# Two-layer feed-forward and differential-attention trunk with split float32 matmuls

A Trainium2 kernel in Tile, and a series of changes to it. Each change is traced through the code, then its result is given.

The kernel runs two layers over 256 tokens, each an `ffn`, a `mixer` and a second `ffn`, and each of these ends in a `Norm`. `stream` brings a weight chunk by DMA into a `raw` tile; ScalarE copies it into an F32R `hi` tile, VectorE puts the remainder into `lo`, and TensorE forms the products hi·hi, lo·hi and hi·lo in PSUM. `gemm_a2` produces transposed activations, while `gemm_b`, `gemm_b2` and `gemm_first` produce token rows. Short jobs such as attention heads, transposes and the spatial gate are generators that `beside` queues and `beat` advances between matmuls. TensorE keeps the order of the code under `manual_schedule`; the other engines may be reordered, and semaphores and slot releases order everything that shares a tile.

## The inputs

The reference program's inputs, by name, type and shape:

~~~text
x: float32 [1, 256, 1024]
w_in: float32 [2, 1024, 7168]
gate_b: float32 [2, 2, 1024]
sgu_ln_g: float32 [2, 1024]
sgu_ln_b: float32 [2, 1024]
sgu_w: float32 [2, 8, 128, 128]
sgu_b: float32 [2, 8, 128]
lam: float32 [2, 4, 64]
diff_ln_g: float32 [2, 128]
w_branch: float32 [2, 2, 1024, 1024]
w_out: float32 [2, 1024, 1024]
ffn_w1: float32 [2, 2, 1024, 2816]
ffn_w3: float32 [2, 2, 1024, 2816]
ffn_w2: float32 [2, 2, 2816, 1024]
ln_g: float32 [2, 3, 1024]
ln_b: float32 [2, 3, 1024]
~~~

## The kernel

This version passes the check below.

~~~python
import math
from contextlib import ExitStack, contextmanager, nullcontext
import numpy as np
import concourse.bass as bass
import concourse.tile as tile
from concourse import mybir
from concourse._compat import with_exitstack
from concourse.masks import make_causal_mask, make_identity
F32 = mybir.dt.float32
F32R = mybir.dt.float32r
BF16 = mybir.dt.bfloat16
I32 = mybir.dt.int32
AF = mybir.ActivationFunctionType
ALU = mybir.AluOpType
AX = mybir.AxisListType
P = 128
D = 1024
T = 256
NT = T // P
KT = D // P
DEPTH = 2
DFF = 2816
FT = DFF // P
FB = 4
HEADS = 8
HD = 64
GROUPS = 8
ALPHA = (2.0 * DEPTH) ** 0.25
EPS = 1e-5
CH = 2048
HC = CH // 2
NEG = -1e30
ROPE_THETA = 10000.0
STEP = 1000
WARM = 37
BIG = 3e38
RAW, HL = 4, 4
RSQRT_START = -554050368.0
def lambda_init(layer):
    return 0.8 - 0.6 * math.exp(-0.3 * layer)
@with_exitstack
def trunk(ctx, tc, x, xT, w13a, w13b, w2, wb, wqk, wa, wbr, wo, gateb, sgug, sgub, sguwT, sgubias, lam, diffg,
          lng, lnb, lngT, lnbT, cosT, sinT, out):
    nc = tc.nc
    V, A, G, PE = nc.vector, nc.scalar, nc.gpsimd, nc.tensor
    ctx.enter_context(tc.manual_schedule(engines={mybir.EngineType.PE}))
    const = ctx.enter_context(tc.tile_pool(name="const", bufs=1))
    raw_pool = ctx.enter_context(tc.tile_pool(name="raw", bufs=RAW))
    hi_pool = ctx.enter_context(tc.tile_pool(name="hi", bufs=HL))
    lo_pool = ctx.enter_context(tc.tile_pool(name="lo", bufs=HL))
    xs = ctx.enter_context(tc.tile_pool(name="xs", bufs=2))
    act = ctx.enter_context(tc.tile_pool(name="act", bufs=31))
    res = ctx.enter_context(tc.tile_pool(name="res", bufs=2))
    tmp = ctx.enter_context(tc.tile_pool(name="tmp", bufs=2))
    small = ctx.enter_context(tc.tile_pool(name="small", bufs=3))
    psum = ctx.enter_context(tc.tile_pool(name="psum", bufs=4, space=bass.MemoryType.PSUM))
    serial = [0]
    def name(s):
        serial[0] += 1
        return f"{s}_{serial[0]}"
    def banks():
        return psum.tile([P, 2, 512], F32, tag="main", name=name("bank"), bufs=2)
    def side_bank():
        return psum.tile([P, 512], F32, tag="side", name=name("sbank"))
    def slots(s, n, dtype=F32):
        return [act.tile([P, 512], dtype, tag="slot", name=name(s)) for _ in range((n + 1) // 2)]
    def view(tiles, per=2):
        return lambda k: tiles[k // per][:, (k % per) * T : (k % per + 1) * T]
    def both(k):
        return x_cat[k // 4][:, k % 4]
    def parts(f):
        return (lambda k: f(k)[:, :T]), (lambda k: f(k)[:, T:])
    def t512(s, n=2):
        return tmp.tile([P, 512], F32, tag="main", name=name(s), bufs=n)
    def s512(s, n=4):
        return tmp.tile([P, 512], F32, tag="side", name=name(s), bufs=n)
    def sm(s, n, dtype=F32, bufs=2):
        return small.tile([P, n], dtype, tag=f"{s}{n}", name=name(s), bufs=bufs)
    chunk = [0]
    def step():
        chunk[0] += 1
        tc.cur_priority = chunk[0] * STEP
    tc.cur_priority = 0
    @contextmanager
    def soon():
        was = tc.cur_priority
        tc.cur_priority = max(0, was - 2 * STEP)
        yield
        tc.cur_priority = was
    clock = [0.0]
    tasks = []
    def beat(w):
        clock[0] += w
        for task in list(tasks):
            if task[0] <= clock[0]:
                turn(task)
    def turn(task):
        try:
            task[0] = clock[0] + next(task[1])
        except StopIteration:
            tasks.remove(task)
    def beside(task, delay):
        tasks.append([clock[0] + delay, task])
    def finish_tasks():
        while tasks:
            for task in list(tasks):
                turn(task)
    latest, added, emptied, silu, turned_by = [None, None], [None], [None], [None], [None]
    def behind(ins):
        return tc.issue_after(ins) if ins is not None else nullcontext()
    def stream(src, width=CH, sub=CH, lent=False, after=(None, None)):
        step()
        raw = raw_pool.tile([P, CH], F32, tag="raw", name=name("raw"))
        nc.sync.dma_start(raw[:, :width], src)
        out = []
        for o in range(0, width, HC):
            if lent:
                hi, lo = ([act.tile([P, 512], F32R, tag="slot", name=name(n)) for _ in range(2)] for n in ("lhi", "llo"))
                at = [(hi[j], lo[j]) for j in range(2)]
            else:
                if o == 0:
                    full = [p.tile([P, CH], F32R, tag=n, name=name("w" + n)) for p, n in ((hi_pool, "hi"), (lo_pool, "lo"))]
                hi, lo = (v[:, o : o + HC] for v in full)
                if sub == CH:
                    at = [[v[:, :width] for v in full]][o:]
                else:
                    at = [(hi[:, p : p + sub], lo[:, p : p + sub]) for p in range(0, HC, sub)]
            for p, (h, w) in zip(range(0, HC, sub), at):
                r = raw[:, o + p : min(o + p + sub, width)]
                with behind(latest[0]):
                    A.activation(h, r, AF.Copy)
                with behind(after[o // HC] or latest[1]):
                    V.tensor_tensor(out=w, in0=r, in1=h.bitcast(F32), op=ALU.subtract)
            out.append((hi, lo))
        return out
    def split(hi, lo, src):
        a = A.activation(hi, src, AF.Copy)
        return a.ins, V.tensor_tensor(out=lo, in0=src, in1=hi.bitcast(F32), op=ALU.subtract).ins
    def rsqrt(v, eps):
        ve, y = sm("ve", 1), sm("yi", 1, I32)
        V.tensor_scalar(out=ve, in0=v, scalar1=eps, scalar2=None, op0=ALU.add)
        V.tensor_scalar(out=y, in0=ve.bitcast(I32), scalar1=-0.5, scalar2=RSQRT_START, op0=ALU.mult, op1=ALU.add)
        y = y.bitcast(F32)
        for e in (-26 / 27, -8 / 9, -2 / 3):
            a, z = sm("nwa", 1), sm("nwy", 1)
            V.tensor_scalar(out=a, in0=y, scalar1=y, scalar2=ve, op0=ALU.mult, op1=ALU.mult)
            V.tensor_scalar(out=z, in0=a, scalar1=3.0 * 2.0 ** e, scalar2=y, op0=ALU.subtract, op1=ALU.mult)
            y = z
        return y
    def rsqrt4(v, scale):
        ve, y = sm("ve", 4), sm("yi", 4, I32)
        G.tensor_scalar(out=ve, in0=v, scalar1=scale, scalar2=None, op0=ALU.mult)
        G.tensor_scalar(out=y, in0=ve.bitcast(I32), scalar1=-0.5, scalar2=RSQRT_START, op0=ALU.mult, op1=ALU.add)
        y = y.bitcast(F32)
        for e in (-26 / 27, -8 / 9, -2 / 3):
            a, z = sm("nwa", 4), sm("nwy", 4)
            G.tensor_tensor(out=a, in0=y, in1=y, op=ALU.mult)
            G.tensor_tensor(out=a, in0=a, in1=ve, op=ALU.mult)
            G.tensor_scalar(out=a, in0=a, scalar1=3.0 * 2.0 ** e, scalar2=None, op0=ALU.subtract)
            G.tensor_tensor(out=z, in0=a, in1=y, op=ALU.mult)
            y = z
        return y
    def three(ps, xh, xl, w_hi, w_lo, start, stop):
        for n, (w, xx) in enumerate([(w_hi, xh), (w_lo, xh), (w_hi, xl)]):
            PE.matmul(ps, xx, w, start=start and n == 0, stop=stop and n == 2)
    def gemm_a2(srcs, xc, zs, rs=lambda: s512("r"), scale=1.0):
        b, got = [], []
        for src in srcs:
            got += stream(src)
            b.append(banks())
            for j, (hi, _) in enumerate(got[-2:]):
                for k in range(KT):
                    PE.matmul(b[-1][:, j], hi[:, k * P : (k + 1) * P], xc(k), start=k == 0, stop=False)
                beat(0.65)
        for n, ps in enumerate(b):
            r, z = rs(), zs(n)
            for j, (_, lo) in enumerate(got[2 * n : 2 * n + 2]):
                for k in range(KT):
                    PE.matmul(ps[:, j, :T], lo[:, k * P : (k + 1) * P], xc(k)[:, :T], start=False, stop=k == KT - 1)
                if j == 0:
                    beat(0.35)
            r2, z2 = (v.rearrange("p (j t) -> p j t", j=2) for v in (r, z))
            emptied[0] = A.activation(r2, ps[:, :, T:], AF.Copy, scale=scale).ins
            if scale == 1.0:
                a = V.tensor_tensor(out=z2, in0=ps[:, :, :T], in1=r2, op=ALU.add)
            else:
                a = V.scalar_tensor_tensor(out=z2, in0=ps[:, :, :T], scalar=scale, in1=r2, op0=ALU.mult, op1=ALU.add)
            added[0] = a.ins
            beat(0.35)
            yield n, z
    def rows_b(ps, t, k0, piece, xh, xl, kts, c0=0, n=512):
        hi, lo = piece
        for j in range(2):
            k, o = k0 + j, j * 512 + c0
            wh, wl = (w[j][:, c0 : c0 + n] if isinstance(w, list) else w[:, o : o + n] for w in (hi, lo))
            three(ps[:, :n], xh(k)[:, t * P : (t + 1) * P], xl(k)[:, t * P : (t + 1) * P], wh, wl,
                  k == 0, k == kts - 1)
        beat(n / 1024)
    def gemm_b(src, kts, xh, xl, done, tail=4, last=()):
        b = banks()
        blocks = [[(b[:, 0], 0, 512)]]
        if last:
            b2 = banks()
            blocks.append([((b, b2)[c > 0][:, 1], c, n) for c, n in last])
        else:
            blocks.append([(b[:, 1], 0, 512)])
        held = []
        for c in range(0, kts, 4):
            nk = min(4, kts - c)
            for i, piece in enumerate(stream(src[:, c * 512 : (c + nk) * 512], nk * 512)):
                k = c + 2 * i
                if k >= kts - tail:
                    held.append((k, piece))
                    continue
                for t in range(NT):
                    for ps, o, n in blocks[t]:
                        rows_b(ps, t, k, piece, xh, xl, kts, o, n)
        for t in range(NT):
            for ps, o, n in blocks[t]:
                for k, piece in held:
                    rows_b(ps, t, k, piece, xh, xl, kts, o, n)
                done(t, ps[:, :n], o, n)
    def gemm_b2(srcs, xh, xl, done, norm=None):
        lent, after = [False] * 4, [(None, None)] * 4
        if norm:
            lent = [True, True, False, False]
            after[1:3] = (None, norm.ends[0]), (norm.ends[0], norm.ends[0])
        ps = [[b[:, m] for m in range(2)] for b in (banks() for _ in range(NT))]
        got = [[None] * 4 for _ in range(2)]
        for t in range(NT):
            for c in range(2):
                if norm:
                    norm.ready(t, c)
                    after[3] = [norm.xlo.get((0, 1))] * 2
                for m in range(2):
                    n = 2 * c + m
                    if t == 0:
                        got[m][2 * c : 2 * c + 2] = stream(srcs[m][:, c * CH : (c + 1) * CH], sub=512, lent=lent[n],
                                                           after=after[n])
                    for i in range(2 * c, 2 * c + 2):
                        rows_b(ps[t][m], t, 2 * i, got[m][i], xh, xl, KT)
            with behind(latest[0] if t == 0 else None):
                done(t, ps[t])
    def gemm_first(srcs, done):
        step()
        ps = [[b[:, m] for m in range(2)] for b in (banks() for _ in range(NT))]
        raw = [[raw_pool.tile([P, CH], F32, tag="raw", name=name("raw")) for _ in range(2)] for _ in range(2)]
        for k0, nk in ((0, 1), (1, 1), (2, 1), (3, 1), (4, 2), (6, 2)):
            xr = slots("xraw", 2)[0][:, : nk * T]
            nc.sync.dma_start(xr, xT[:, k0 * T : (k0 + nk) * T])
            c, k = k0 // 4, k0 % 4
            if nk == 2 or k % 2 == 0:
                w = [p.tile([P, CH], F32R, tag=n, name=name("w" + n)) for p, n in ((hi_pool, "hi"), (lo_pool, "lo"))]
                w = [[v[:, m * HC : (m + 1) * HC] for v in w] for m in range(2)]
            for m in range(2):
                (A if k0 + m == 0 else nc.sync).dma_start(raw[c][m][:, k * 512 : (k + nk) * 512],
                                                          srcs[m][:, k0 * 512 : (k0 + nk) * 512])
            x = x_cat[c][:, k : k + nk]
            split(x[:, :, :T], x[:, :, T:], xr.rearrange("p (k t) -> p k t", k=nk))
            ws = [[[v[:, (k + j) % 2 * 512 : (k + j) % 2 * 512 + 512] for v in w[m]] for m in range(2)]
                  for j in range(nk)]
            for j in range(nk):
                for m in range(2):
                    split(*ws[j][m], raw[c][m][:, (k + j) * 512 : (k + j + 1) * 512])
            end = k0 + nk == KT
            for ts in ((0,), (1,)) if end else ((0, 1),):
                for j in range(nk):
                    for m in range(2):
                        hi, lo = ws[j][m]
                        for y, o in ((hi, 0), (hi, T), (lo, 0)):
                            for t in ts:
                                PE.matmul(ps[t][m], x[:, j, o + t * P : o + (t + 1) * P], y,
                                          start=k0 + j == 0 and o == 0 and y is hi,
                                          stop=k0 + j == KT - 1 and y is lo)
                        beat(0.25 * len(ts))
                if end:
                    done(ts[0], ps[ts[0]])
    warm = const.tile([P, P], BF16, name="warm")
    V.memset(warm, 0.0)
    A.activation(sm("first", 1), warm[:, :1], AF.Silu)
    b = side_bank()
    for _ in range(WARM):
        PE.matmul(b[:, :P], warm, warm, start=True, stop=True)
    x_cat = [xs.tile([P, 4, 512], F32R, tag="x", name=name("x")) for _ in range(2)]
    ident = const.tile([P, P], F32, name="ident")
    make_identity(nc, ident)
    mask = const.tile([P, T], F32, name="mask")
    cos_t = const.tile([P, T], F32, name="cos_t")
    sin_t = const.tile([P, T], F32, name="sin_t")
    dgs = const.tile([P, DEPTH], F32, name="dgs")
    gbh = const.tile([P, DEPTH, 2, KT], F32, name="gbh")
    ln_g, ln_b = (const.tile([P, DEPTH, 3, KT], F32, name=n) for n in ("ln_g", "ln_b"))
    neg_lam = []
    x_tok = [res.tile([P, D], F32, tag="y", name=name("xtok")) for _ in range(NT)]
    def setup(after):
        G.memset(mask[:, :P], 0.0)
        make_causal_mask(nc, mask[:, P:], NEG)
        lam_t = s512("lam").rearrange("p (l f d) -> p l f d", l=DEPTH, f=4)
        for dst, src in ((x_tok[0], x[:P, :]), (x_tok[1], x[P:, :]), (cos_t, cosT), (sin_t, sinT), (dgs, diffg),
                         (gbh, gateb), (ln_g, lngT), (ln_b, lnbT), (lam_t, lam.partition_broadcast(P))):
            first = dst
            while len(first.shape) > 2:
                first = first[:, 0]
            V.tensor_copy(first[:, :1], after)
            G.dma_start(dst, src)
        yield 12
        with behind(added[0]):
            V.tensor_scalar(out=gbh, in0=gbh, scalar1=0.5, scalar2=None, op0=ALU.mult)
        pr = s512("lampr").rearrange("p (l f d) -> p l f d", l=DEPTH, f=4)[:, :, :2]
        for j in range(2):
            with behind(added[0]):
                V.tensor_tensor(out=pr[:, :, j], in0=lam_t[:, :, 2 * j], in1=lam_t[:, :, 2 * j + 1], op=ALU.mult)
        ls = const.tile([P, DEPTH, 2], F32, name="ls")
        V.tensor_reduce(out=ls, in_=pr, op=ALU.add, axis=AX.X)
        A.activation(ls, ls, AF.Exp)
        for l in range(DEPTH):
            nl = const.tile([P, 1], F32, name=f"neg_lam{l}")
            V.tensor_scalar(out=nl, in0=ls[:, l, 1:2], scalar1=ls[:, l, 0:1], scalar2=-lambda_init(l),
                            op0=ALU.subtract, op1=ALU.add)
            neg_lam.append(nl)
            with behind(added[0]):
                V.tensor_scalar(out=dgs[:, l : l + 1], in0=dgs[:, l : l + 1], scalar1=1.0 - lambda_init(l),
                                scalar2=None, op0=ALU.mult)
    def bc_load(src, after):
        t = res.tile([P, D], F32, tag="bc", name=name("bc"), bufs=2)
        V.tensor_copy(t[:, :1], after)
        G.dma_start(t, src.partition_broadcast(P))
        return t
    class Norm:
        def __init__(self, l, i, scale, eps, after, last=False):
            self.scale, self.eps, self.last, self.done = scale, eps, last, set()
            self.ends, self.xlo = [None] * NT, {}
            self.gT, self.bT = (v[:, l, i] for v in (ln_g, ln_b))
            self.y = x_tok
            self.group = 256 if last else 512
            self.st = [sm("st", D // self.group * 6, bufs=2) for _ in range(NT)]
            self.g, self.b = bc_load(lng[l, i], after), bc_load(lnb[l, i], after)
            if last:
                A.activation(self.g, self.g, AF.Copy, scale=-0.5)
                self.minus = s512("minus")
                A.activation(self.minus[:, :P], ident, AF.Copy, scale=-1.0)
                self.eps_t = self.minus[:, 2 * P : 2 * P + 1]
                V.memset(self.eps_t, eps)
                with behind(silu[0]):
                    A.activation(sm("first", 1), mask[:, :1], AF.Sqrt)
            else:
                self.x = [xs.tile([P, 4, 512], F32R, tag="x", name=name("x")) for _ in range(2)]
        def part(self, t, c, ps):
            s = slice(c, c + ps.shape[1])
            with behind(self.xlo.get((0, 0))):
                V.scalar_tensor_tensor(out=self.y[t][:, s], in0=self.y[t][:, s], scalar=self.scale, in1=ps,
                                       op0=ALU.mult, op1=ALU.add)
            for o in range(s.start, s.stop, self.group):
                g = o // self.group * 6
                V.bn_stats(out=self.st[t][:, g : g + 6], in_=self.y[t][:, o : o + self.group])
            if self.last and t == NT - 1 and s.stop < D:
                V.tensor_tensor(out=self.y[t][:, s], in0=self.y[t][:, s], in1=self.g[:, s], op=ALU.mult)
        def finish(self, t, waits):
            y = self.y[t]
            mv = sm("mv", 2)
            V.bn_aggr(out=mv, in_=self.st[t])
            if not self.last:
                r = rsqrt(mv[:, 1:2], self.eps)
                for s in (slice(0, 512), slice(512, D)):
                    self.ends[t] = V.tensor_scalar(out=y[:, s], in0=y[:, s], scalar1=mv[:, 0:1], scalar2=r,
                                                   op0=ALU.subtract, op1=ALU.mult).ins
                beside(self.turned(t, waits), 0)
                return
            cuts = [slice(*c) for c in ((768, D), (0, 512), (512, 768))]
            ve, sd, r, a = (sm(n, 1) for n in ("ve", "nwy", "nwa", "nwy"))
            G.tensor_scalar(out=ve, in0=mv[:, 1:2], scalar1=self.eps, scalar2=None, op0=ALU.add)
            A.activation(sd, mv[:, 1:2], AF.Sqrt, bias=self.eps_t)
            rows = [y[:, s] for s in cuts]
            if t == NT - 1:
                rows[1:] = [side_bank()[:, : s.stop - s.start] for s in cuts[1:]]
                for b, s in zip(rows[1:], cuts[1:]):
                    PE.matmul(b, ident, y[:, s], start=True, stop=False)
                diag = self.minus[:, P : 2 * P]
                A.activation(diag, self.minus[:, :P], AF.Copy, scale=mv[:, 0:1])
                for b, s in zip(rows[1:], cuts[1:]):
                    PE.matmul(b, diag, self.g[:, s], start=False, stop=True)
            for s in cuts[: 1 if t == NT - 1 else 3]:
                V.scalar_tensor_tensor(out=y[:, s], in0=y[:, s], scalar=mv[:, 0:1], in1=self.g[:, s],
                                       op0=ALU.subtract, op1=ALU.mult)
            V.reciprocal(out=r, in_=sd)
            V.tensor_scalar(out=a, in0=r, scalar1=r, scalar2=ve, op0=ALU.mult, op1=ALU.mult)
            V.tensor_scalar(out=r, in0=a, scalar1=3.0, scalar2=r, op0=ALU.subtract, op1=ALU.mult)
            for n, (s, v) in enumerate(zip(cuts, rows)):
                V.scalar_tensor_tensor(out=y[:, s], in0=v, scalar=r, in1=self.b[:, s], op0=ALU.mult, op1=ALU.add)
                (nc.sync, A)[n % 2].dma_start(out[t * P : (t + 1) * P, s], y[:, s])
        def turned(self, t, waits):
            for h in range(2):
                yield waits[h]
                self.turn(t, h)
            yield 8
            with behind(self.xlo[1, 1]):
                for v, op in ((self.g, ALU.mult), (self.b, ALU.add)):
                    V.tensor_tensor(out=self.y[t], in0=self.y[t], in1=v, op=op)
        def ready(self, t, h):
            assert (t, h) in self.done, (t, h)
        def turn(self, t, h):
            self.done.add((t, h))
            b = side_bank()
            for k in range(4):
                PE.transpose(b[:, k * P : (k + 1) * P], self.y[t][:, h * 512 + k * P : h * 512 + (k + 1) * P], ident)
            xf = s512("xf")
            hi, lo = (self.x[h][:, :, o + t * P : o + (t + 1) * P] for o in (0, T))
            with soon():
                for k in range(4):
                    s, f = slice(k * P, (k + 1) * P), slice(h * 4 + k, h * 4 + k + 1)
                    A.activation(xf[:, s], b[:, s], AF.Identity, scale=self.gT[:, f], bias=self.bT[:, f])
                with behind((None, self.ends[1])[h] if t == 0 else None):
                    last = split(hi, lo, xf.rearrange("p (k t) -> p k t", k=4))
            self.xlo[t, h] = last[1]
            if (t, h) == (1, 1):
                latest[:] = last
        def close(self):
            nonlocal x_cat
            if not self.last:
                x_cat = self.x
            return self
    def ffn(l, f, i, norm, last=False):
        xh, xl = parts(both)
        h_hi = [act.tile([P, 512], F32R, tag="slot", name=name("hhi")) for _ in range(FT // 2)]
        h_lo = [act.tile([P, 512], F32R, tag="slot", name=name("hlo")) for _ in range(FT // 2)]
        hh, hl = view(h_hi), view(h_lo)
        def front(t, ps):
            s = t512("silu")
            A.activation(s, ps[0], AF.Silu)
            V.tensor_tensor(out=s, in0=s, in1=ps[1], op=ALU.mult)
            beside(turned(t, s), 2)
        def turned(t, s):
            b = side_bank()
            for k in range(FB):
                PE.transpose(b[:, k * P : (k + 1) * P], s[:, k * P : (k + 1) * P], ident)
            b4 = b.rearrange("p (k t) -> p k t", k=4)
            for j in range(2):
                hi = h_hi[j].rearrange("p (k t) -> p k t", k=2)[:, :, t * P : (t + 1) * P]
                lo = h_lo[j].rearrange("p (k t) -> p k t", k=2)[:, :, t * P : (t + 1) * P]
                split(hi, lo, b4[:, 2 * j : 2 * j + 2])
            yield 0
        if norm is None:
            gemm_first([w13b[l, f, 0], w13b[l, f, 1]], front)
        else:
            gemm_b2([w13b[l, f, 0], w13b[l, f, 1]], xh, xl, front, norm=norm)
        for j in range(FB, FT, 2):
            z = tmp.tile([P, 2, 2, T], F32, tag="pair", name=name("z"), bufs=1)
            for _ in gemm_a2([w13a[l, f, j - FB + m] for m in range(2)], both, lambda m: z[:, m].rearrange("p j t -> p (j t)")):
                pass
            s = z[:, :, 0]
            silu[0] = A.activation(s, s, AF.Silu).ins
            V.tensor_tensor(out=s, in0=s, in1=z[:, :, 1], op=ALU.mult)
            split(*(v[j // 2].rearrange("p (k t) -> p k t", k=2) for v in (h_hi, h_lo)), s)
            s = z[:, 0, 0]
            if norm is None and j == FB:
                beside(setup(s[:, :1]), 0)
        ln = Norm(l, i, 2.0 * ALPHA, 4.0 * EPS, s[:, :1], last)
        gemm_b(w2[l, f, 0], FT, hh, hl, lambda t, p, c, n: ln.part(t, 0, p))
        def done(t, p, c, n):
            ln.part(t, 512 + c, p)
            if c + n == 512:
                ln.finish(t, ((2, 1.5), (2, 1))[t])
        gemm_b(w2[l, f, 1], FT, hh, hl, done, tail=14, last=((0, 256), (256, 256)) if last else ())
        return ln.close()
    def mixer(l, i, norm):
        xh, xl = parts(both)
        V_, VAL_ = 0, 1
        U_, GA_, GB_ = 0, 1, 2
        val = [act.tile([P, 2, 512], F32, tag="val", name=name("val"), bufs=2) for _ in range(NT)]
        def got_val(t, ps):
            for h in range(2):
                A.activation(val[t][:, h], ps[h], AF.Copy)
        gemm_b2([wb[l, VAL_, 0], wb[l, VAL_, 1]], xh, xl, got_val, norm=norm)
        hb = slots("hb", 2 * KT, F32R)
        def rope(src, scale, last=False):
            (_, z), = gemm_a2([src], both, lambda m: slots("z", 2)[0], lambda: t512("r"), scale)
            sw, r = t512("swap"), slots("qk", 2)[0]
            for q in range(4):
                o, i = q * 32, (q ^ 1) * 32
                nc.sync.dma_start(sw[o : o + 32, :], z[i : i + 32, :])
            r3, z3, s3 = (v.rearrange("p (j t) -> p j t", j=2) for v in (r, z, sw))
            c, s = (v.unsqueeze(1).to_broadcast([P, 2, T]) for v in (cos_t, sin_t))
            V.tensor_tensor(out=r3, in0=z3, in1=c, op=ALU.mult)
            turned_by[0] = G.tensor_tensor(out=s3, in0=s3, in1=s, op=ALU.mult).ins
            def rest():
                with behind(None if last else added[0]):
                    V.tensor_tensor(out=r, in0=r, in1=sw, op=ALU.add)
                yield 0
            beside(rest(), 1.25 if last else 1.55)
            return r
        def attend(hp, qT, kT):
            mx, sums = sm("mx", 8), sm("sums", 8)
            c4 = sm("c", 4)
            rc = sm("rc", 4)
            def rows(z, m, j, o, n):
                return z[m * HD : (m + 1) * HD, j * T + o : j * T + o + n]
            def exps(t):
                nk = (t + 1) * P
                banks = [side_bank() for _ in range(2)]
                for j in range(2):
                    for m in range(2):
                        PE.matmul(banks[m][:, j * nk : (j + 1) * nk], rows(qT, m, j, t * P, P), rows(kT, m, j, 0, nk),
                                  start=True, stop=True)
                pp = []
                for m in range(2):
                    o = m * 4 + t * 2
                    p = s512("pp", 4)[:, : 2 * nk]
                    for j in range(2):
                        s, a = slice(j * nk, (j + 1) * nk), slice(o + j, o + j + 1)
                        V.tensor_tensor_reduce(out=p[:, s], in0=banks[m][:, s], in1=mask[:, T - nk :], scale=-1.0,
                                               scalar=BIG, op0=ALU.add, op1=ALU.min, accum_out=mx[:, a])
                        A.activation(p[:, s], p[:, s], AF.Exp, bias=mx[:, a], scale=-1.0, accum_out=sums[:, a])
                    pp.append(p)
                return pp
            def less(t, pp):
                nk = (t + 1) * P
                for j in range(2):
                    s = slice(j * nk, (j + 1) * nk)
                    V.scalar_tensor_tensor(out=pp[0][:, s], in0=pp[1][:, s], scalar=c4[:, t * 2 + j : t * 2 + j + 1],
                                            in1=pp[0][:, s], op0=ALU.mult, op1=ALU.add)
                return pp[0]
            second = exps(1)
            yield 0.6
            first = exps(0)
            V.reciprocal(out=rc, in_=sums[:, 4:])
            V.scalar_tensor_tensor(out=c4, in0=rc, scalar=neg_lam[l], in1=sums[:, :4], op0=ALU.mult, op1=ALU.mult)
            second, first = less(1, second), less(0, first)
            yield 2.6
            b = side_bank()
            for j in range(2):
                for c in range(2):
                    o = (j * 2 + c) * P
                    PE.transpose(b[:, o : o + P], second[:, o : o + P], ident)
            aT1 = slots("aT", 2)[0]
            A.activation(aT1, b, AF.Copy)
            b = side_bank()
            for j in range(2):
                PE.transpose(b[:, j * P : (j + 1) * P], first[:, j * P : (j + 1) * P], ident)
            aT0 = slots("aT", 2)[0][:, :T]
            A.activation(aT0, b[:, :T], AF.Copy)
            yield 2.3
            b = side_bank()
            for j in range(2):
                h = hp * 2 + j
                v = [val[c][:, h // 4, (h % 4) * P : (h % 4 + 1) * P] for c in range(2)]
                PE.matmul(b[:, j * P : (j + 1) * P], aT0[:, j * P : (j + 1) * P], v[0], start=True, stop=True)
                for c in range(2):
                    PE.matmul(b[:, T + j * P : T + (j + 1) * P], aT1[:, (j * 2 + c) * P : (j * 2 + c + 1) * P],
                               v[c], start=c == 0, stop=c == 1)
            on = slots("on", 2)[0]
            A.activation(on, b, AF.Copy)
            ss, s2 = sm("ss", 4), sm("s2", 4)
            A.activation(s2, sums[:, :4], AF.Square, scale=(2 * HD * EPS) ** 0.5)
            for q in range(4):
                s = slice(q * P, (q + 1) * P)
                A.activation(b[:, s], b[:, s], AF.Square, accum_out=ss[:, q : q + 1])
            yield 2
            with behind(turned_by[0]):
                G.tensor_tensor(out=ss, in0=s2, in1=ss, op=ALU.add)
            r = rsqrt4(ss, 1.0 / (2 * HD))
            yield 2
            for q in range(4):
                s = slice(q * P, (q + 1) * P)
                with behind(emptied[0]):
                    A.activation(on[:, s], on[:, s], AF.Copy, scale=r[:, q : q + 1])
            yield 0.9
            b = side_bank()
            for j in range(2):
                for t in range(NT):
                    PE.transpose(b[:, j * T + t * P : j * T + (t + 1) * P], on[:, (t * 2 + j) * P : (t * 2 + j + 1) * P],
                                  ident)
            dl = dgs[:, l : l + 1]
            for j in range(2):
                h, s = hb[hp * 2 + j], slice(j * T, (j + 1) * T)
                A.activation(h[:, :T], b[:, s], AF.Copy, scale=dl)
                V.scalar_tensor_tensor(out=h[:, T:], in0=b[:, s], scalar=dl, in1=h[:, :T].bitcast(F32),
                                        op0=ALU.mult, op1=ALU.subtract)
        for hp in range(HEADS // 2):
            qT = rope(wqk[l, hp, 0], HD ** -0.5)
            kT = rope(wqk[l, hp, 1], 1.0, hp == HEADS // 2 - 1)
            beside(attend(hp, qT, kT), 3.9)
        gates = []
        for br, sec in ((0, GA_), (1, GB_)):
            gt = slots("gate", KT)
            gates.append(gt)
            for c in range(KT // 2):
                (_, b), = gemm_a2([wa[l, sec, c]], both, lambda m: t512("gz"), lambda: t512("r"))
                for n in range(2):
                    s = slice(n * T, (n + 1) * T)
                    A.activation(gt[c][:, s], b[:, s], AF.Tanh, scale=0.5,
                                 bias=gbh[:, l, br, c * 2 + n : c * 2 + n + 1])
        vg = [act.tile([P, 2, 512], F32, tag="val", name=name("vg"), bufs=2) for _ in range(NT)]
        vst = [sm("vst", 12, bufs=2) for _ in range(NT)]
        for h in range(2):
            def got_v(t, ps, c, n):
                A.activation(vg[t][:, h], ps, AF.Gelu)
                V.bn_stats(out=vst[t][:, h * 6 : h * 6 + 6], in_=vg[t][:, h])
            gemm_b(wb[l, V_, h], KT, xh, xl, got_v)
        g_bc, b_bc = bc_load(sgug[l], vst[0][:, :1]), bc_load(sgub[l], vst[0][:, :1])
        for t in range(NT):
            mv = sm("mv", 2)
            V.bn_aggr(out=mv, in_=vst[t])
            r = rsqrt(mv[:, 1:2], EPS)
            for h in range(2):
                s = slice(h * 512, h * 512 + 512)
                V.scalar_tensor_tensor(out=vg[t][:, h], in0=vg[t][:, h], scalar=mv[:, 0:1], in1=g_bc[:, s],
                                        op0=ALU.subtract, op1=ALU.mult)
                V.scalar_tensor_tensor(out=vg[t][:, h], in0=vg[t][:, h], scalar=r, in1=b_bc[:, s],
                                        op0=ALU.mult, op1=ALU.add)
        wsT, bsb = slots("wsT", 4), slots("bsb", 4)
        for h in range(2):
            s = slice(h * 512, h * 512 + 512)
            G.dma_start(wsT[h], sguwT[l][:, s])
            G.affine_select(out=wsT[h], in_=wsT[h], compare_op=ALU.is_ge, fill=0.0, base=0,
                            pattern=[[0, GROUPS // 2], [1, P]], channel_multiplier=-1)
            G.dma_start(bsb[h], sgubias[l][s].partition_broadcast(P))
        ha = slots("ha", 2 * KT, F32R)
        def spatial(gp, uu):
            b = side_bank()
            for j in range(2):
                g = gp * 2 + j
                s = slice((g % 4) * P, (g % 4 + 1) * P)
                for t in range(NT):
                    PE.matmul(b[:, j * T + t * P : j * T + (t + 1) * P], vg[t][:, g // 4, s], wsT[g // 4][:, s],
                               start=True, stop=True)
            s1 = s512("sgu", 4)
            bias = bsb[gp // 2][:, (gp % 2) * T : (gp % 2 + 1) * T].rearrange("p (j t) -> p j t", j=2)
            for t in range(NT):
                V.tensor_tensor(out=s1.rearrange("p (j n t) -> p j n t", j=2, n=2)[:, :, t],
                                 in0=b.rearrange("p (j n t) -> p j n t", j=2, n=2)[:, :, t], in1=bias, op=ALU.add)
            V.tensor_tensor(out=s1, in0=s1, in1=uu, op=ALU.mult)
            for j in range(2):
                h = ha[gp * 2 + j]
                split(h[:, :T], h[:, T:], s1[:, j * T : (j + 1) * T])
            yield 0
        for gp in range(GROUPS // 2):
            uu = slots("u", 2)[0]
            (_, uu), = gemm_a2([wa[l, U_, gp]], both, lambda m: uu)
            A.activation(uu, uu, AF.Gelu)
            beside(spatial(gp, uu), 3)
        def branch(br, h):
            for c in range(0, KT // 2, 2):
                for m, b in gemm_a2([wbr[l, br, c + m] for m in range(2)], lambda k: h[k], lambda m: t512("bz")):
                    g = gates[br][c + m]
                    V.scalar_tensor_tensor(out=g, in0=g, scalar=1.0, in1=b, op0=ALU.add, op1=ALU.mult)
                    yield c + m, g
        for _ in branch(1, hb):
            pass
        m_hi, m_lo = slots("mhi", KT, F32R), slots("mlo", KT, F32R)
        for c, m in branch(0, ha):
            V.tensor_tensor(out=m, in0=m, in1=gates[1][c], op=ALU.add)
            split(m_hi[c], m_lo[c], m)
        ln = Norm(l, i, 2.0 * ALPHA, 4.0 * EPS, m[:, :1])
        def done(t, ps):
            for h in range(2):
                ln.part(t, h * 512, ps[h])
            ln.finish(t, ((2, 1.5), (2, 1))[t])
        gemm_b2([wo[l, 0], wo[l, 1]], view(m_hi), view(m_lo), done)
        return ln.close()
    norm = None
    for l in range(DEPTH):
        norm = ffn(l, 0, 0, norm)
        norm = mixer(l, 1, norm)
        norm = ffn(l, 1, 2, norm, last=l == DEPTH - 1)
_INS = ["x", "xT", "w13a", "w13b", "w2", "wb", "wqk", "wa", "wbr", "wo", "gateb", "sgug", "sgub", "sguwT", "sgubias",
        "lam", "diffg", "lng", "lnb", "lngT", "lnbT", "cosT", "sinT"]
def _layout(i):
    c = np.ascontiguousarray
    L = DEPTH
    f = {k: np.asarray(v) for k, v in i.items()}
    x = f["x"].reshape(T, D)
    o = {"x": x, "xT": c(x.reshape(T, KT, P).transpose(2, 1, 0)).reshape(P, KT * T)}
    def cols(w):
        k, n = w.shape[-2:]
        w = w.reshape(*w.shape[:-2], k // P, P, n // P, P)
        a = w.ndim
        return w.transpose(*range(a - 4), a - 2, a - 3, a - 4, a - 1)
    def pairs(w):
        w = cols(w)
        lead = w.shape[:-4]
        n = w.shape[-4]
        w = w.reshape(*lead, n // 2, 2, P, KT, P)
        a = w.ndim
        return c(w.transpose(*range(a - 4), a - 3, a - 4, a - 2, a - 1)).reshape(*lead, n // 2, P, CH)
    def halves(w):
        k, n = w.shape[-2:]
        w = w.reshape(*w.shape[:-2], k // P, P, n // 512, 512)
        a = w.ndim
        w = c(w.transpose(*range(a - 4), a - 2, a - 3, a - 4, a - 1))
        return w.reshape(*w.shape[:-2], (k // P) * 512)
    nb = FB * P
    w1, w3 = f["ffn_w1"], f["ffn_w3"]
    o["w13a"] = c(np.stack([cols(w1[..., nb:]), cols(w3[..., nb:])], axis=4)).reshape(L, 2, FT - FB, P, CH)
    o["w13b"] = c(np.concatenate([halves(w1[..., :nb]), halves(w3[..., :nb])], axis=2))
    o["w2"] = halves(f["ffn_w2"])
    u, v, q, k, val, ga, gb = (f["w_in"][:, :, s * D : (s + 1) * D] for s in range(7))
    o["wb"] = np.stack([halves(w) for w in (v, val)], axis=1)
    o["wqk"] = np.stack([pairs(w) for w in (q, k)], axis=2)
    o["wa"] = np.stack([pairs(w) for w in (u, ga, gb)], axis=1)
    o["wbr"] = pairs(f["w_branch"])
    o["wo"] = halves(f["w_out"])
    o["gateb"] = c(f["gate_b"].reshape(L, 2, KT, P).transpose(3, 0, 1, 2))
    o["sgug"], o["sgub"] = f["sgu_ln_g"], f["sgu_ln_b"]
    o["sguwT"] = c(f["sgu_w"].transpose(0, 3, 1, 2)).reshape(L, P, GROUPS * P)
    o["sgubias"] = f["sgu_b"].reshape(L, GROUPS * P)
    o["lam"] = f["lam"]
    o["diffg"] = c(f["diff_ln_g"].T)
    o["lng"], o["lnb"] = f["ln_g"], f["ln_b"]
    for k in ("lng", "lnb"):
        o[k + "T"] = c(o[k].reshape(L, 3, KT, P).transpose(3, 0, 1, 2))
    inv = np.float32(ROPE_THETA) ** (-np.arange(0, HD, 2, dtype=np.float32) / np.float32(HD))
    ang = np.arange(T, dtype=np.float32)[:, None] * inv.astype(np.float32)[None, :]
    cs = np.cos(ang.astype(np.float64)).astype(np.float32).T
    sn = np.sin(ang.astype(np.float64)).astype(np.float32).T
    o["cosT"] = c(np.concatenate([cs, cs, cs, cs]))
    o["sinT"] = c(np.concatenate([-sn, sn, -sn, sn]))
    return o
def kernel(**inputs):
    import concourse.bacc as bacc
    from concourse.bass_utils import run_bass_kernel_spmd
    arrays = _layout(inputs)
    nc = bacc.Bacc("TRN2", target_bir_lowering=False, num_devices=1, dynamic_dma_scratch_size=4096)
    feed, args = {}, []
    for n in _INS:
        a = np.ascontiguousarray(arrays[n])
        feed[f"in_{n}"] = a
        args.append(nc.dram_tensor(f"in_{n}", a.shape, mybir.dt.from_np(a.dtype), kind="ExternalInput").ap())
    out = nc.dram_tensor("out_x", (T, D), F32, kind="ExternalOutput").ap()
    with tile.TileContext(nc) as tc:
        trunk(tc, *args, out)
    r = run_bass_kernel_spmd(nc, [feed], core_ids=[0])
    return r.results[0]["out_x"].reshape(1, T, D)
~~~

## The check

Each version is built for the chip and then run in the instruction-level simulator with its race detector on. The run must end, and the outputs must be finite and agree with the reference within bounds. A version can fail by a data race (a PSUM bank conflict among them), a semaphore race, a deadlock, NaN or inf, wrong values, a read of memory that it has not written, or a refusal by the build. The simulator fills memory that was never written with NaN and refuses most reads of bytes that still belong to an earlier tile. Tile gives a tile its slot at its first write; tiles of one tag take their slots in the order in which the code first writes them, while other ready work may be reordered; a deadlock over slots is found when the kernel is built.

## Change 1, to the kernel above

~~~diff
--- before.py
+++ after.py
@@ -250,8 +250,8 @@
             nc.sync.dma_start(xr, xT[:, k0 * T : (k0 + nk) * T])
             c, k = k0 // 4, k0 % 4
             if nk == 2 or k % 2 == 0:
-                w = [p.tile([P, CH], F32R, tag=n, name=name("w" + n)) for p, n in ((hi_pool, "hi"), (lo_pool, "lo"))]
-                w = [[v[:, m * HC : (m + 1) * HC] for v in w] for m in range(2)]
+                w = [[p.tile([P, HC], F32R, tag=n, name=name("w" + n)) for p, n in ((hi_pool, "hi"), (lo_pool, "lo"))]
+                     for _ in range(2)]
             for m in range(2):
                 (A if k0 + m == 0 else nc.sync).dma_start(raw[c][m][:, k * 512 : (k + nk) * 512],
                                                           srcs[m][:, k0 * 512 : (k0 + nk) * 512])
~~~

In `gemm_first`, the weight pieces for the two sources become separate half-width `hi` and `lo` tiles, where one full-width tile per tag was sliced in two. Two things are to be checked: whether `w[m]` still yields the `hi` and `lo` of source `m` for `ws`, and whether eight tiles per tag can pass through `HL` = 4 slots, each freed by matmuls that do not wait on later tiles.

`nk == 2 or k % 2 == 0` holds at `k0` = 0, 2, 4 and 6. The new comprehension builds, once for each of two sources, a list of one `hi` and one `lo` tile of `HC` = 1024 columns, so `w[m]` is the pair of source `m`. `ws` cuts it at `(k + j) % 2 * 512`, which gives 0:512 and 512:1024, both inside the tile, and `split` writes each cut before a matmul reads it.

Four builds of two give eight tiles per tag. The pair built at `k0` = 0 is read last by the matmuls of `k0` = 1, the pair of 2 by those of 3, and TensorE keeps code order. When `k0` = 4 writes the fifth `hi`, these four hold the slots; the matmuls that free the first pair need only `x_cat`, their own `ws` and the PSUM opened before the loop. The seventh, at `k0` = 6, needs the pair of 2, freed by the matmuls of 3. Every holder is released by code that stands before the waiting write. `stream` still makes slots `CH` wide, so SBUF use is unchanged.

Verdict: it passes the check.

Result: the version passed the check.

## Change 2, on top of change 1

~~~diff
--- before.py
+++ after.py
@@ -34,7 +34,7 @@
 STEP = 1000
 WARM = 37
 BIG = 3e38
-RAW, HL = 4, 4
+RAW, HL = 4, 8
 RSQRT_START = -554050368.0
 def lambda_init(layer):
     return 0.8 - 0.6 * math.exp(-0.3 * layer)
@@ -49,7 +49,7 @@
     hi_pool = ctx.enter_context(tc.tile_pool(name="hi", bufs=HL))
     lo_pool = ctx.enter_context(tc.tile_pool(name="lo", bufs=HL))
     xs = ctx.enter_context(tc.tile_pool(name="xs", bufs=2))
-    act = ctx.enter_context(tc.tile_pool(name="act", bufs=31))
+    act = ctx.enter_context(tc.tile_pool(name="act", bufs=27))
     res = ctx.enter_context(tc.tile_pool(name="res", bufs=2))
     tmp = ctx.enter_context(tc.tile_pool(name="tmp", bufs=2))
     small = ctx.enter_context(tc.tile_pool(name="small", bufs=3))
@@ -58,8 +58,8 @@
     def name(s):
         serial[0] += 1
         return f"{s}_{serial[0]}"
-    def banks():
-        return psum.tile([P, 2, 512], F32, tag="main", name=name("bank"), bufs=2)
+    def bank():
+        return psum.tile([P, 512], F32, tag="main", name=name("bank"))
     def side_bank():
         return psum.tile([P, 512], F32, tag="side", name=name("sbank"))
     def slots(s, n, dtype=F32):
@@ -108,25 +108,21 @@
     latest, added, emptied, silu, turned_by = [None, None], [None], [None], [None], [None]
     def behind(ins):
         return tc.issue_after(ins) if ins is not None else nullcontext()
-    def stream(src, width=CH, sub=CH, lent=False, after=(None, None)):
+    def stream(src, width=CH, sub=HC, lent=(), after=(None, None)):
         step()
         raw = raw_pool.tile([P, CH], F32, tag="raw", name=name("raw"))
         nc.sync.dma_start(raw[:, :width], src)
         out = []
         for o in range(0, width, HC):
-            if lent:
+            if o // HC in lent:
                 hi, lo = ([act.tile([P, 512], F32R, tag="slot", name=name(n)) for _ in range(2)] for n in ("lhi", "llo"))
                 at = [(hi[j], lo[j]) for j in range(2)]
             else:
-                if o == 0:
-                    full = [p.tile([P, CH], F32R, tag=n, name=name("w" + n)) for p, n in ((hi_pool, "hi"), (lo_pool, "lo"))]
-                hi, lo = (v[:, o : o + HC] for v in full)
-                if sub == CH:
-                    at = [[v[:, :width] for v in full]][o:]
-                else:
-                    at = [(hi[:, p : p + sub], lo[:, p : p + sub]) for p in range(0, HC, sub)]
+                hi = hi_pool.tile([P, HC], F32R, tag="hi", name=name("whi"))
+                lo = lo_pool.tile([P, HC], F32R, tag="lo", name=name("wlo"))
+                at = [(hi[:, p : p + sub], lo[:, p : p + sub]) for p in range(0, HC, sub)]
             for p, (h, w) in zip(range(0, HC, sub), at):
-                r = raw[:, o + p : min(o + p + sub, width)]
+                r = raw[:, o + p : o + p + sub]
                 with behind(latest[0]):
                     A.activation(h, r, AF.Copy)
                 with behind(after[o // HC] or latest[1]):
@@ -167,27 +163,27 @@
         b, got = [], []
         for src in srcs:
             got += stream(src)
-            b.append(banks())
-            for j, (hi, _) in enumerate(got[-2:]):
+            for hi, _ in got[-2:]:
+                b.append(bank())
                 for k in range(KT):
-                    PE.matmul(b[-1][:, j], hi[:, k * P : (k + 1) * P], xc(k), start=k == 0, stop=False)
+                    PE.matmul(b[-1], hi[:, k * P : (k + 1) * P], xc(k), start=k == 0, stop=False)
                 beat(0.65)
-        for n, ps in enumerate(b):
-            r, z = rs(), zs(n)
-            for j, (_, lo) in enumerate(got[2 * n : 2 * n + 2]):
-                for k in range(KT):
-                    PE.matmul(ps[:, j, :T], lo[:, k * P : (k + 1) * P], xc(k)[:, :T], start=False, stop=k == KT - 1)
-                if j == 0:
-                    beat(0.35)
-            r2, z2 = (v.rearrange("p (j t) -> p j t", j=2) for v in (r, z))
-            emptied[0] = A.activation(r2, ps[:, :, T:], AF.Copy, scale=scale).ins
+        for n, (_, lo) in enumerate(got):
+            s = slice(n % 2 * T, (n % 2 + 1) * T)
+            if n % 2 == 0:
+                r, z = rs(), zs(n // 2)
+            for k in range(KT):
+                PE.matmul(b[n][:, :T], lo[:, k * P : (k + 1) * P], xc(k)[:, :T], start=False, stop=k == KT - 1)
+            emptied[0] = A.activation(r[:, s], b[n][:, T:], AF.Copy, scale=scale).ins
             if scale == 1.0:
-                a = V.tensor_tensor(out=z2, in0=ps[:, :, :T], in1=r2, op=ALU.add)
+                a = V.tensor_tensor(out=z[:, s], in0=b[n][:, :T], in1=r[:, s], op=ALU.add)
             else:
-                a = V.scalar_tensor_tensor(out=z2, in0=ps[:, :, :T], scalar=scale, in1=r2, op0=ALU.mult, op1=ALU.add)
+                a = V.scalar_tensor_tensor(out=z[:, s], in0=b[n][:, :T], scalar=scale, in1=r[:, s], op0=ALU.mult,
+                                           op1=ALU.add)
             added[0] = a.ins
             beat(0.35)
-            yield n, z
+            if n % 2:
+                yield n // 2, z
     def rows_b(ps, t, k0, piece, xh, xl, kts, c0=0, n=512):
         hi, lo = piece
         for j in range(2):
@@ -197,13 +193,7 @@
                   k == 0, k == kts - 1)
         beat(n / 1024)
     def gemm_b(src, kts, xh, xl, done, tail=4, last=()):
-        b = banks()
-        blocks = [[(b[:, 0], 0, 512)]]
-        if last:
-            b2 = banks()
-            blocks.append([((b, b2)[c > 0][:, 1], c, n) for c, n in last])
-        else:
-            blocks.append([(b[:, 1], 0, 512)])
+        blocks = [[(bank(), c, n) for c, n in (last if t else ()) or ((0, 512),)] for t in range(NT)]
         held = []
         for c in range(0, kts, 4):
             nk = min(4, kts - c)
@@ -221,11 +211,11 @@
                     rows_b(ps, t, k, piece, xh, xl, kts, o, n)
                 done(t, ps[:, :n], o, n)
     def gemm_b2(srcs, xh, xl, done, norm=None):
-        lent, after = [False] * 4, [(None, None)] * 4
+        lent, after = [()] * 4, [(None, None)] * 4
         if norm:
-            lent = [True, True, False, False]
+            lent = [(0, 1), (0,), (), ()]
             after[1:3] = (None, norm.ends[0]), (norm.ends[0], norm.ends[0])
-        ps = [[b[:, m] for m in range(2)] for b in (banks() for _ in range(NT))]
+        ps = [[bank() for _ in range(2)] for _ in range(NT)]
         got = [[None] * 4 for _ in range(2)]
         for t in range(NT):
             for c in range(2):
@@ -243,7 +233,7 @@
                 done(t, ps[t])
     def gemm_first(srcs, done):
         step()
-        ps = [[b[:, m] for m in range(2)] for b in (banks() for _ in range(NT))]
+        ps = [[bank() for _ in range(2)] for _ in range(NT)]
         raw = [[raw_pool.tile([P, CH], F32, tag="raw", name=name("raw")) for _ in range(2)] for _ in range(2)]
         for k0, nk in ((0, 1), (1, 1), (2, 1), (3, 1), (4, 2), (6, 2)):
             xr = slots("xraw", 2)[0][:, : nk * T]
~~~

Weight pieces become half-width `hi`/`lo` tiles in eight slots, PSUM pairs become single `bank()` tiles, `lent` selects halves, and `act` drops to 27 buffers. Two things are to be checked: whether every `act` slot wait, for `ha` beside `hb` and the gates included, ends without needing the waiting write, and whether four `main` banks suffice for each of `gemm_a2`, `gemm_b`, `gemm_b2` and `gemm_first`.

`hb` and the gates hold 8 + 8 `slot` tiles until `branch`; `wsT` and `bsb` hold 2 each. A one-source `gemm_a2` lasts 2 beats and `spatial` is delayed by 3, so at most one later `uu` is written when it runs. The peak is `spatial(2)`: 16, six `ha`, `wsT[1]`, `bsb[1]` and one `uu`, 25 in all. `spatial(3)` reads the last three before its `split`, which leaves 24. `h_hi` and `h_lo` total 22; the three lent halves take 12, of which 7 wait for matmuls of the second `w2` product, which stand earlier in the code. No write meets 27 tiles whose readers stand later in the code, so no wait needs its own write. The `hi` tag needs 7 slots for `tail=14` and 8 for `gemm_b2` without `norm`.

`bank()` is one 2 KiB bank, four under `main` and four under `side`. `gemm_a2` opens 2 or 4, `gemm_b` 2, or 3 with `last`, `gemm_b2` and `gemm_first` 2 × 2. The reads by `emptied`, `added` or `done` all stand before the next product opens a bank. The column blocks of `last` have separate banks, so `start` of one leaves the other's written bits alone.

Verdict: it passes the check.

Result: the version passed the check.

## Change 3, on top of change 2

~~~diff
--- before.py
+++ after.py
@@ -434,16 +434,13 @@
         else:
             gemm_b2([w13b[l, f, 0], w13b[l, f, 1]], xh, xl, front, norm=norm)
         for j in range(FB, FT, 2):
-            z = tmp.tile([P, 2, 2, T], F32, tag="pair", name=name("z"), bufs=1)
-            for _ in gemm_a2([w13a[l, f, j - FB + m] for m in range(2)], both, lambda m: z[:, m].rearrange("p j t -> p (j t)")):
-                pass
-            s = z[:, :, 0]
-            silu[0] = A.activation(s, s, AF.Silu).ins
-            V.tensor_tensor(out=s, in0=s, in1=z[:, :, 1], op=ALU.mult)
-            split(*(v[j // 2].rearrange("p (k t) -> p k t", k=2) for v in (h_hi, h_lo)), s)
-            s = z[:, 0, 0]
-            if norm is None and j == FB:
-                beside(setup(s[:, :1]), 0)
+            for m, z in gemm_a2([w13a[l, f, j - FB + m] for m in range(2)], both, lambda m: t512("silu")):
+                s = z[:, :T]
+                silu[0] = A.activation(s, s, AF.Silu).ins
+                V.tensor_tensor(out=s, in0=s, in1=z[:, T:], op=ALU.mult)
+                split(hh(j + m), hl(j + m), s)
+                if norm is None and j + m == FB:
+                    beside(setup(s[:, :1]), 0)
         ln = Norm(l, i, 2.0 * ALPHA, 4.0 * EPS, s[:, :1], last)
         gemm_b(w2[l, f, 0], FT, hh, hl, lambda t, p, c, n: ln.part(t, 0, p))
         def done(t, p, c, n):
@@ -709,7 +706,7 @@
     import concourse.bacc as bacc
     from concourse.bass_utils import run_bass_kernel_spmd
     arrays = _layout(inputs)
-    nc = bacc.Bacc("TRN2", target_bir_lowering=False, num_devices=1, dynamic_dma_scratch_size=4096)
+    nc = bacc.Bacc("TRN2", target_bir_lowering=False, num_devices=1)
     feed, args = {}, []
     for n in _INS:
         a = np.ascontiguousarray(arrays[n])
~~~

The `ffn` loop handles each `gemm_a2` result separately in a `t512` tile in place of the joint `pair` tile, and the DMA scratch size returns to its default. Two things are to be checked: whether the pools without `pair` fit the SBUF left by the default scratch, and whether the two `main` slots of `tmp` serve `z` beside the `silu` tiles that `turned` still reads.

Without `pair`, `tmp` has two `main` and four `side` slots of 2 KiB, 12 KiB. `const` takes 4.38 KiB, `raw` 4 × 8 = 32, `hi` and `lo` 8 × 4 = 32 each, `xs` 16, `act` 27 × 2 + 2 × 4 = 62, `res` 16 and `small` 1.44. The sum is 207.82 KiB. A partition has 224 KiB and the default scratch takes 16, so about 208 KiB are there and the pools fit.

`front` writes two `silu` tiles, and `turned` is due 2 beats after each. After `gemm_b2` the first is transposed during the `t` = 1 rows; after `gemm_first`, one beat remains and the second 0.65 of `gemm_a2` reaches 2.3. The second tile is transposed at the fourth 0.65, at 2.6. All four hi beats precede the first write of `z`, which is the `added` instruction after a lo pass. Both slots are thus free of later readers when the two `z` come. A third `z` waits for the `split` of the first, and `setup` copies `s[:, :1]` at the next `beat`, inside the same `gemm_a2`. These readers all stand before the waiting write.

Verdict: it passes the check.

Result: the version passed the check.

## Change 4, on top of change 1

~~~diff
--- before.py
+++ after.py
@@ -34,7 +34,7 @@
 STEP = 1000
 WARM = 37
 BIG = 3e38
-RAW, HL = 4, 4
+RAW, HL = 4, 8
 RSQRT_START = -554050368.0
 def lambda_init(layer):
     return 0.8 - 0.6 * math.exp(-0.3 * layer)
~~~

`HL` rises from 4 to 8, giving the `hi` and `lo` pools eight slots each. Two things are to be checked: whether both pools, with slots sized to the widest tile that `stream` or `gemm_first` gives their tag, fit the SBUF beside the other pools, and whether the half-width tiles of `gemm_first` and the full-width tiles of `stream` take and free these slots in order.

`stream` allocates `[P, CH]` F32R under the tags `hi` and `lo`, 2048 × 4 bytes, or 8 KiB per partition. `gemm_first` allocates `[P, HC]` under the same tags, 4 KiB. A slot is sized to the widest tile of its tag, so each of the eight slots is 8 KiB, and the two pools take 64 KiB each.

The pools are opened in the order printed: `const` 4.4 KiB, `raw` 4 × 8 = 32, `hi` 64, `lo` 64, `xs` 2 × 8 = 16, together 180.4 KiB. The Trainium skill, SBUF — State Buffer, gives 224 KiB per partition, and `dynamic_dma_scratch_size=4096` takes 4 of it. Less than 40 KiB remain. `act` comes next and needs 31 slots of 2 KiB plus two `val` tiles of 4 KiB, 70 KiB. It cannot be placed.

The order of grants is sound: `gemm_first` keeps two tiles per tag with later readers, and `tail=14` keeps four full-width ones, both below eight. That does not matter, because the build stops at `act`, before `res`, `tmp` and `small` are placed.

Verdict: the build refuses it.

Result: the version was refused by the build.

~~~text
ValueError: Not enough space for pool "act" with 70 kb per partition, max_allocated=0 in MemoryType.SB. There was 39.46875 kb per partition left
  Pool allocated at kernel.py:52
  line 730, in kernel: trunk(tc, *args, out)
~~~

## Change 5, to the kernel above

~~~diff
--- before.py
+++ after.py
@@ -444,7 +444,7 @@
         else:
             gemm_b2([w13b[l, f, 0], w13b[l, f, 1]], xh, xl, front, norm=norm)
         for j in range(FB, FT, 2):
-            z = tmp.tile([P, 2, 2, T], F32, tag="pair", name=name("z"), bufs=1)
+            z = tmp.tile([P, 2, 2, T], F32, tag="pair", name=name("z"), bufs=2)
             for _ in gemm_a2([w13a[l, f, j - FB + m] for m in range(2)], both, lambda m: z[:, m].rearrange("p j t -> p (j t)")):
                 pass
             s = z[:, :, 0]
~~~

The `z` tile of the `ffn` loop, tag `pair`, gets two buffers in place of one. Two things are to be checked: whether the second `pair` slot fits the SBUF beside 31 `act` buffers, the full-width `hi` and `lo` pools and the 4096-byte DMA scratch, and whether `setup` and `Norm` read `s[:, :1]` before the slot of that `z` is written again.

`z` is `[P, 2, 2, T]` in F32, 4 × 256 × 4 bytes, or 4 KiB per partition, so two `pair` slots take 8 KiB. `tmp` also holds two `main` and four `side` tiles of 2 KiB, 12 KiB, which makes 20 KiB.

Ahead of `tmp` stand `const` with 4.4 KiB, `raw` 32, `hi` 4 × 8 = 32, `lo` 32, `xs` 16, `act` 31 × 2 + 2 × 4 = 70 and `res` with `y` and `bc` 8 + 8 = 16, together 202.4 KiB. The Trainium skill, SBUF — State Buffer, gives 224 KiB per partition; the 4096-byte scratch leaves 220. Less than 18 KiB remain for a pool of 20, so `tmp` cannot be placed, and `small` has still to follow.

The readers of `s[:, :1]` are in order. `setup` runs at the first `beat` of the next `gemm_a2`, in its hi pass, before that product writes its own `z`. `Norm` copies it in `bc_load` right after the loop, before any later `pair` tile. The bytes alone end the build.

Verdict: the build refuses it.

Result: the version was refused by the build.

~~~text
ValueError: Not enough space for pool "tmp" with 20 kb per partition, max_allocated=0 in MemoryType.SB. There was 17.46875 kb per partition left
  Pool allocated at kernel.py:54
  line 730, in kernel: trunk(tc, *args, out)
~~~

## Change 6, on top of change 2

~~~diff
--- before.py
+++ after.py
@@ -434,7 +434,7 @@
         else:
             gemm_b2([w13b[l, f, 0], w13b[l, f, 1]], xh, xl, front, norm=norm)
         for j in range(FB, FT, 2):
-            z = tmp.tile([P, 2, 2, T], F32, tag="pair", name=name("z"), bufs=1)
+            z = tmp.tile([P, 2, 2, T], F32, tag="pair", name=name("z"), bufs=2)
             for _ in gemm_a2([w13a[l, f, j - FB + m] for m in range(2)], both, lambda m: z[:, m].rearrange("p j t -> p (j t)")):
                 pass
             s = z[:, :, 0]
~~~

The `z` tile of the `ffn` loop, tag `pair`, gets two buffers in place of one, beside half-width `hi`/`lo` tiles and 27 `act` buffers. Two things are to be checked: whether each `z` keeps its slot until `split` and the readers of `s[:, :1]` are done, and whether all pools with the second `pair` slot fit the SBUF left by the 4096-byte DMA scratch.

The loop `range(FB, FT, 2)` makes nine `z` tiles per `ffn`. Each is written by the `added` instructions, goes through `AF.Silu` and the multiply in place, and is read by `split` in the same trip. `setup(s[:, :1])` is queued with delay 0 and makes its copies at the first `beat` of the next `gemm_a2`, which falls in the hi pass, before that product writes its `z`. `Norm` copies `s[:, :1]` twice through `bc_load` right after the loop, before any later `pair` tile. A slot goes on only when every access of its tile is done, and all these readers stand before the third tile's first write, so two slots rotate without a circle.

Two `pair` slots of 4 KiB bring `tmp` to 4 + 8 + 8 = 20 KiB. `const` takes 4.4, `raw` 32, `hi` and `lo` 8 × 4 = 32 each, since every tile of these tags is `HC` wide, `xs` 16, `act` 27 × 2 + 2 × 4 = 62, `res` 16 and `small` 1.4. The sum is 215.8 KiB. A partition's 224 KiB less the 4 KiB scratch is 220, so each pool is placed.

Verdict: it passes the check.

Result: the version passed the check.
